# A change to a kernel

A Trainium2 kernel in Tile for eight cores. Each change is traced through the code before it is run; then its result is given, and at the end why.

## The inputs

From the reference program:

~~~python
D_MODEL = 1024
BATCH = 1
SEQ = 256
DEPTH = 1
GRID_W = 64
CTX_LEN = 256
D_MIX = D_MODEL
D_FOURIER = D_MIX // 4
FOURIER_GROUPS = 4
D_FG = D_FOURIER // FOURIER_GROUPS
HEAD_DIM = 64
NA_HEADS = (D_MIX // 2) // HEAD_DIM
D_NA = NA_HEADS * HEAD_DIM
D_CONV = D_MIX - D_FOURIER - D_NA
CONV_WIDTH = 3
D_IN_PROJ = D_FOURIER + 3 * D_NA + 3 * D_CONV
NA_KH = 8
NA_KW = 16
NA_QB = 16
NA_KB = 32
N_GROUPS = 4
EXPERTS_PER_GROUP = 8
N_EXPERTS = N_GROUPS * EXPERTS_PER_GROUP
TOP_K = 2
D_EXPERT = 512
EPS = 1e-6
NEG_INF = -1e30
kernel_name = "hybrid_fourier_natten_shortconv_hmoe_dit"
_drawn_inputs = setup_float32
def setup_float32(seed: int = 0) -> dict:
    key = jax.random.key(0)
    ks = jax.random.split(key, 24)
    d = D_MODEL
    nrm = lambda k, shape, s: jax.random.normal(k, shape, jnp.float32) * s
    return {
        "x": nrm(ks[0], (BATCH, SEQ, d), 1.0),
        "c": nrm(ks[1], (BATCH, d), 1.0),
        "ctx": nrm(ks[2], (BATCH, CTX_LEN, d), 1.0),
        "c_ctx": nrm(ks[3], (d,), 1.0),
        "w_ada": nrm(ks[4], (DEPTH, d, 6 * d), 0.5 * d ** -0.5),
        "b_ada": nrm(ks[5], (DEPTH, 6 * d), 0.02),
        "norm1": 1.0 + nrm(ks[6], (DEPTH, d), 0.05),
        "norm2": 1.0 + nrm(ks[7], (DEPTH, d), 0.05),
        "w_in": nrm(ks[8], (DEPTH, d, D_IN_PROJ), d ** -0.5),
        "w_fourier": nrm(ks[9], (DEPTH, D_FOURIER, D_FOURIER), D_FOURIER ** -0.5),
        "w_conv": nrm(ks[10], (DEPTH, CONV_WIDTH, D_CONV), CONV_WIDTH ** -0.5),
        "rpb": nrm(ks[11], (DEPTH, NA_HEADS, 2 * NA_KH - 1, 2 * NA_KW - 1), 0.1),
        "w_out": nrm(ks[12], (DEPTH, D_MIX, d), D_MIX ** -0.5),
        "w_rg": nrm(ks[13], (DEPTH, d, N_GROUPS), d ** -0.5),
        "b_rg": nrm(ks[14], (DEPTH, N_GROUPS), 0.01),
        "w_re": nrm(ks[15], (DEPTH, d, N_EXPERTS), d ** -0.5),
        "b_re": nrm(ks[16], (DEPTH, N_EXPERTS), 0.01),
        "w_gate": nrm(ks[17], (DEPTH, N_EXPERTS, d, D_EXPERT), d ** -0.5),
        "w_up": nrm(ks[18], (DEPTH, N_EXPERTS, d, D_EXPERT), d ** -0.5),
        "w_down": nrm(ks[19], (DEPTH, N_EXPERTS, D_EXPERT, d), D_EXPERT ** -0.5),
        "norm_final": 1.0 + nrm(ks[20], (d,), 0.05),
    }
def setup_float32(seed=0):
    import zlib
    import numpy as np
    out = dict(_drawn_inputs(seed))
    spreads = {}
    factors = {'norm2': 2.891, 'rpb': 8.0, 'b_rg': 8.0, 'b_re': 5.854}
    for name, (base, spread) in spreads.items():
        noise = np.random.default_rng([zlib.crc32(name.encode()), seed]).standard_normal(out[name].shape)
        drawn = base * np.exp(spread * noise) if base else spread * noise
        out[name] = __import__('jax').numpy.asarray(drawn.astype(out[name].dtype))
    for name, factor in factors.items():
        out[name] = (out[name] * factor).astype(out[name].dtype)
    return out
def setup_inputs():
    return {k: jnp.asarray(v).astype(jnp.bfloat16) for k, v in setup_float32(0).items()}
~~~

## The kernel

This version passes the check below. Parts that the changes do not touch are left out, as marked.

~~~python
import math
import ml_dtypes
import numpy as np
import concourse.bass as bass
import concourse.tile as tile
from concourse import mybir
F = mybir.dt.float32
R = mybir.dt.float32r
I32 = mybir.dt.int32
B = mybir.dt.bfloat16
H = mybir.dt.float16
A = mybir.ActivationFunctionType
Op = mybir.AluOpType
AX = mybir.AxisListType
ET = mybir.EngineType
GROUPS = [list(range(8))]
EPS = 1e-6
CAP = 32
INFLIGHT = 4
EXPSET = "natural_log_exp_and_others"
def input_shard_spec():
    all8 = ("core_a", "core_b", "hbm")
    return {
        "c": (None, all8),
        "c_ctx": (all8,),
        "w_ada": (None, all8, None),
        "w_gate": (None, all8, None, None),
        "w_up": (None, all8, None, None),
        "w_down": (None, all8, None, None),
    }
def _tables():
# ... lines 32 to 39 left out
    start = np.clip(qc - 8, 0, 48)
    valid = (kc[None, :] >= start[:, None]) & (kc[None, :] < start[:, None] + 16)
    vm = valid.astype(np.float64)
    iota = np.tile(np.arange(1.0, CAP + 1.0), (128, 1))
    lims = np.tile(CAP * np.arange(1.0, 8.0), (128, 1))
# ... lines 45 to 58 left out
    tabs = np.concatenate([dft, cs4.reshape(128, 256)], 1)
    return small, tabs.astype(np.float16)
def kernel(tc, ins, outs):
    nc = tc.nc
# ... lines 63 to 68 left out
    V, S, G, PE, SY = nc.vector, nc.scalar, nc.gpsimd, nc.tensor, nc.sync
    with tc.sbuf_pool(name="sb", bufs=1) as sb, tc.psum_pool(name="ps", bufs=4) as pp, tc.manual_schedule(engines={ET.PE, ET.Activation, ET.DVE, ET.SP}):
        share = {'xt': 'g0', 'xg': 'g0', 'ct': 'g1', 'wir': 'g2', 'wi': 'g3', 'xall': 'g3', 'wada': 'g4', 'evA': 'g4', 'xm': 'g5', 'evB': 'g5', 'jk': 'g7', 'pt': 'g7', 'G0': 'g7', 'wA': 'g8', 'yo': 'g8', 'wB': 'g9', 'lga': 'g10', 'pr0': 'g12', 'pr1': 'g13', 'hh': 'g14', 'gbt': 'g15', 'chp': 'g16', 'c3': 'g17', 'pkA': 'g18', 'pkB': 'g19', 'stw': 'g19', 'qT': 'g20', 'Gr': 'g20', 'vtok': 'g21', 'x1q': 'g21', 'dgh': 'g22', 'xsT': 'g22', 'dgl': 'g23', 'x1': 'g23', 'kT': 'g24', 'fdup': 'g28', 'xat': 'g28', 'vT': 'g26', 'wfo': 'g29', 'xa': 'g29', 'fT': 'g31', 'lgp': 'g31', 'si': 'g12', 'he': 'g14', 'heT': 'g15', 'xgx': 'g0', 'G0x': 'g7', 'Grx': 'g20', 'stwx': 'g21', 'six': 'g12', 'hex': 'g25', 'heTx': 'g24', 'g2b': 'g4', 'sel': 'g5', 'x1s': 'g26', 'yin': 'g9', 'fin': 'g2', 'ysl0': 'g16', 'ysl768': 'g17', 'yslx': 'g1', 'ysl512': 'g26', 'x2n': 'g18', 'x2q': 'g23', 'pk': 'g22', 'blkf': 'g13'}
        def T(shape, dt, name):
            return sb.tile(shape, dt, name=name, tag=share.get(name, name))
        turn, default = [0], [None]
        def PS(name, shape=(128, 512), dt=F, tag=None):
            turn[0] += 1
            return pp.tile(list(shape), dt, name=name, tag=tag or default[0] or ("pa", "pb")[turn[0] % 2])
        S.preload_act_table_set(EXPSET)
        c2 = T([128, 2], B, "c2")
        S.dma_start(out=c2[:, 0:1], in_=ins["c"][0].unsqueeze(1), allow_slow_non_contiguous=True)
        S.dma_start(out=c2[:, 1:2], in_=ins["c_ctx"][:].unsqueeze(1), allow_slow_non_contiguous=True)
        small = T([128, 487], B, "small")
        S.dma_start(out=small[:], in_=small_d[:])
# ... lines 84 to 99 left out
        for base, n in ((256, 64), (2048, 32), (768, 64), (1280, 64), (0, 32), (1792, 32), (2304, 32)):
            wi_cols.append((o, n, base))
            o += n
        def load_wi(i):
            o, n, base = wi_cols[i]
            SY.dma_start(out=wi[:, :, o:o + n], in_=wi_src[:, :, bass.ds(pid * n + base, n)])
        def load_x(dst, nm):
            src = ins[nm][0].rearrange("(t p) d -> p t d", p=128)
            for t in range(2):
                SY.dma_start(out=dst[:, t], in_=src[:, t])
        load_x(xt, "x")
        load_x(ct, "ctx")
# ... lines 112 to 131 left out
        for j in range(4):
            for e in range(4):
                for w, name in ((wg, "w_gate"), (wu, "w_up")):
                    src = ins[name][0, e].rearrange("(k p) f -> p k f", p=128)
                    pieces.append((w[:, e, 2 * j:2 * j + 2, :], src[:, 2 * j:2 * j + 2, :]))
        for d0, d1 in ((0, 512), (512, 768), (768, 1024)):
            for m0 in (0, 2):
                for e in range(4):
                    src = ins["w_down"][0, e].rearrange("(m p) d -> p m d", p=128)
                    sl = (slice(None), slice(m0, m0 + 2), slice(d0, d1))
                    pieces.append((wd[:, e][sl], src[sl]))
        dmas = []
        def after(inst, other, why):
            tc.add_manual_dep(inst.ins, other.ins.name, mybir.DependencyInfo(mybir.DependencyClass.Sync, mybir.DependencyReason.DATA), reason=why)
        def order(inst, other):
            tc.add_manual_dep(inst.ins, other.ins.name, mybir.DependencyInfo(mybir.DependencyClass.NoSync, mybir.DependencyReason.DATA), reason="order")
        for j, (dst, src) in enumerate(pieces):
            d = SY.dma_start(out=dst, in_=src)
            depth = INFLIGHT if j < len(pieces) - 16 else 2 * INFLIGHT
            after(d, dmas[j - depth], "pace") if j >= depth else None
            dmas.append(d)
        ones_f = T([128, 16], F, "ones_f")
        V.memset(ones_f[:], 1.0)
        ones_r = T([128, 2], R, "ones_r")
        V.tensor_copy(ones_r[:], ones_f[:, 0:2])
        ones_b = T([128, 128], B, "ones_b")
        V.memset(ones_b[:], 1.0)
        eps = T([128, 1], F, "eps")
        V.memset(eps[:], EPS)
        chp = T([96, 258], R, "chp")
        V.tensor_scalar(out=chp[64:96, 0:258:257], in0=ones_f[64:96, 0:2], scalar1=0.0, scalar2=None, op0=Op.mult)
        probe = T([128, 1], F, "probe")
        V.tensor_copy(probe[:], ones_f[:, bass.ds(pidv, 1)])
        def warm(n):
            b = PS("warm")
            for i in range(n):
                PE.matmul(b[:], ones_b[:], ones_b[:, 0:1].to_broadcast([128, 512]), start=(i == 0), stop=(i == n - 1))
        ce = T([128, 2], F, "ce")
        S.activation(ce[:], c2[:], A.Exp, scale=-1.0)
        V.tensor_scalar(out=ce[:], in0=ce[:], scalar1=1.0, scalar2=None, op0=Op.add)
        V.reciprocal(ce[:], ce[:])
        csb = T([128, 2, 2], B, "csb")
        V.tensor_tensor(out=csb[:, :, 0], in0=ce[:], in1=c2[:], op=Op.mult)
# ... lines 175 to 182 left out
        mga = T([128, 8, 32], F, "mga")
        with tc.collective(replica_groups=GROUPS, shared_outs=[mga[:]], sems=1, stream="s1") as cc:
            (r,) = cc.sems
            cc.remote_dma_broadcast_einops(mga[:], pma[:], remote_sem=r, repeat="R p f -> S p R f")
# ... lines 187 to 196 left out
        for d in late:
            after(d, last_pma, "late")
        ident_f = T([128, 128], F, "ident_f")
        V.tensor_copy(ident_f[:], ident)
# ... lines 201 to 208 left out
        dgl = T([128, 4, 128], B, "dgl")
        def sq_s(t, src):
            S.activation(jk[:, 0], src, A.Square, scale=1.0 / 32, accum_out=ss[:, t:t + 1])
        def inv_rms(v):
            sl = slice(2 * v, 2 * v + 2)
            S.activation(rstd[:, sl], ss[:, sl], A.Ln, bias=eps[:])
            S.activation(rstd[:, sl], rstd[:, sl], A.Exp, scale=-0.5)
        def diag(t):
            V.tensor_scalar(out=dgh[:, t], in0=ident_f[:], scalar1=rstd[:, t:t + 1], scalar2=None, op0=Op.mult)
            V.scalar_tensor_tensor(out=dgl[:, t], in0=ident_f[:], scalar=rstd[:, t:t + 1], in1=dgh[:, t], op0=Op.mult, op1=Op.subtract)
        psT = []
        def transposes(v, src):
            for j in range(4):
                b = PS("psT")
                psT.append(b)
                for k in range(2):
                    for t in range(2):
                        dst = b[:, 256 * k + 128 * t:256 * k + 128 * t + 128]
                        w = src[:, t, 128 * (2 * j + k):128 * (2 * j + k) + 128]
                        PE.matmul(dst, w, dgh[:, 2 * v + t], start=True, stop=False)
                        PE.matmul(dst, w, dgl[:, 2 * v + t], start=False, stop=True)
        mda = T([128, 16, 2], F, "mda")
        a1 = T([128, 8, 2], F, "a1")
        xm = T([128, 8, 512], R, "xm")
        wir = T([128, 8, 320], R, "wir")
        def modx(v, k, eng):
            src = psT[4 * v + k // 2][:, 256 * (k % 2):256 * (k % 2) + 256]
            dst = xm[:, k, 256 * v:256 * v + 256]
            if eng == 0:
                V.tensor_scalar(out=dst, in0=src, scalar1=a1[:, k, v:v + 1], scalar2=mda[:, k, v:v + 1], op0=Op.mult, op1=Op.add)
            else:
                S.activation(dst, src, A.Identity, scale=a1[:, k, v:v + 1], bias=mda[:, k, v:v + 1])
        def conv_w(i, eng):
            o, n, _ = wi_cols[i]
            return eng(wir[:, :, o:o + n], wi[:, :, o:o + n])
        sq_s(0, xt[:, 0])
        V.scalar_tensor_tensor(out=jk[:, 1], in0=xt[:, 1], scalar=1.0 / 1024, in1=xt[:, 1], op0=Op.mult, op1=Op.mult, accum_out=ss[:, 1:2])
        inv_rms(0)
        diag(0)
        diag(1)
        vec = T([128, 64], F, "vec")
        V.tensor_copy(vec[:], psv[:])
        V.tensor_scalar(out=vec[:, 8:16], in0=vec[:, 8:16], scalar1=1.0, scalar2=None, op0=Op.add)
        transposes(0, xt)
        sq_s(2, ct[:, 0])
# ... lines 254 to 258 left out
        V.tensor_reduce(out=mda[:].rearrange("p m v -> p (m v)"), in_=mga[:].rearrange("p r c -> p c r"), axis=AX.X, op=Op.add)
        V.tensor_tensor(out=mda[:], in0=mda[:], in1=vec[:, 0:16].unsqueeze(2).to_broadcast([128, 16, 2]), op=Op.add)
        V.tensor_tensor(out=a1[:], in0=mda[:, 8:16], in1=vec[:, 48:56].unsqueeze(2).to_broadcast([128, 8, 2]), op=Op.mult)
# ... lines 262 to 282 left out
        for v in range(2):
            for k in range(8):
                PE.matmul(p2[:, 256 * v:256 * v + 256], wir[:, k, 96:224], xm[:, k, 256 * v:256 * v + 256], start=(k == 0 and v == 0), stop=(k == 7 and v == 1), skip_group_check=True)
        for k in range(8):
            PE.matmul(p3[0:96, 0:256], wir[:, k, 224:320], xm[:, k, 0:256], start=(k == 0), stop=(k == 7))
        S.activation(qT[:], p1[0:64, 0:256], A.Copy, scale=0.125)
        S.copy(kT[:, 0:256], p2[0:64, 0:256])
        V.tensor_copy(kT[:, 256:512], p2[0:64, 256:512])
        S.copy(vT[64:128], p2[64:128])
        idr = T([128, 128], R, "idr")
        G.tensor_copy(idr[:], ident)
        i2r = T([32, 128], R, "i2r")
        i32 = ident[0:32, 0:32].unsqueeze(1).to_broadcast([32, 2, 32])
        G.tensor_copy(i2r[:, 0:64].rearrange("p (a q) -> p a q", a=2), i32)
        G.tensor_scalar(out=i2r[:, 64:128].rearrange("p (a q) -> p a q", a=2), in0=i32, scalar1=-1.0, scalar2=None, op0=Op.mult)
        vadd = T([128, 64], B, "vadd")
        G.tensor_scalar(out=vadd[:], in0=vmask, scalar1=-1.0, scalar2=1e30, op0=Op.add, op1=Op.mult)
# ... lines 300 to 324 left out
        for t in range(2):
            PE.matmul(pss[t][:, 0:256], perm, bias[:, 2 - 2 * t:6 - 2 * t, :].rearrange("p r c -> p (r c)"), start=True, stop=False, skip_group_check=True)
            PE.matmul(pss[t][:, 0:256], qT[:, 128 * t:128 * t + 128], kT[:, 0:256], start=False, stop=False, skip_group_check=True)
            PE.matmul(pss[t][:, 256:512], qT[:, 128 * t:128 * t + 128], kT[:, 256:512], start=False, stop=True, skip_group_check=True)
            mx.append(T([128, 1], F, f"mx{t}"))
            sm.append(T([128, 1], F, f"sm{t}"))
            pr.append(T([128, 512], R, f"pr{t}"))
            dgr.append(T([128, 128], R, f"dgr{t}"))
        S.copy(hh[64:96], p3[64:96, 0:256])
        S.activation(gbt[0:32], p3[32:64, 0:256], A.Copy, scale=0.125)
        V.tensor_copy(fT[:], p3[0:32, 0:256])
        psvv = PS("psvv")
# ... lines 337 to 339 left out
        for h in range(2):
            PE.matmul(psfe[:, 64 * h:64 * h + 64], fT[:, 0:128], i2r[:, 0:64], start=True, stop=False)
            PE.matmul(psfe[:, 64 * h:64 * h + 64], fT[:, 128:256], i2r[:, 64 * h:64 * h + 64], start=False, stop=True)
        psm2 = PS("psm2")
        for m in range(32):
# ... lines 345 to 347 left out
        for t in range(2):
            V.tensor_reduce(out=mx[t][:], in_=pss[t][:], axis=AX.X, op=Op.max, negate=True)
            S.activation(pr[t][:], pss[t][:], A.Exp, bias=mx[t][:], accum_out=sm[t][:])
        wcf = T([96, 3], F, "wcf")
        wdg = T([96, 3, 32], R, "wdg")
        order(G.tensor_copy(wcf[64:96], wcv[64:96]), bias_done)
        for w in range(3):
            wdg_done = G.tensor_scalar(out=wdg[64:96, w], in0=ident[64:96, 64:96], scalar1=wcf[64:96, w:w + 1], scalar2=None, op0=Op.mult)
        pkA = T([96, 256], H, "pkA")
        V.tensor_tensor(out=chp[64:96, 1:257], in0=p1[64:96, 0:256], in1=hh[64:96], op=Op.mult)
        for t in range(2):
            V.reciprocal(sm[t][:], sm[t][:])
            V.tensor_scalar(out=dgr[t][:], in0=ident_f[:], scalar1=sm[t][:], scalar2=None, op0=Op.mult)
        pmb = T([128, 40], F, "pmb")
        V.tensor_reduce(out=pmb[:], in_=psm2[:, 0:80].rearrange("p (a h) -> p a h", h=2), axis=AX.X, op=Op.add)
        mgb = T([128, 8, 40], F, "mgb")
        with tc.collective(replica_groups=GROUPS, shared_outs=[mgb[:]], sems=1, stream="s3") as cc:
            (r,) = cc.sems
            cc.remote_dma_broadcast_einops(mgb[:], pmb[:], remote_sem=r, repeat="R p f -> S p R f")
# ... lines 367 to 369 left out
        fdup = T([128, 128], R, "fdup")
        S.copy(fdup[:], psfe[:, 0:128])
        pt = T([128, 4, 256], R, "pt")
        psp = [PS("psp"), PS("psp")]
        psf = PS("psf")
        pso = PS("pso")
        for t in range(2):
# ... lines 377 to 379 left out
            V.tensor_copy(pt[:, 0:2, 128 * t:128 * t + 128], psp[t][:, 0:256].rearrange("p (k q) -> p k q", k=2))
            S.copy(pt[:, 2:4, 128 * t:128 * t + 128], psp[t][:, 256:512].rearrange("p (k q) -> p k q", k=2))
        pcv = PS("pcv")
        for w in range(3):
            PE.matmul(pcv[0:32, 0:256], wdg[64:96, w], chp[64:96, w:w + 256], start=(w == 0), stop=(w == 2))
        psfv = psf[:].rearrange("p (h w n) -> p w n h", h=2, w=2)
        S.copy(pkA[0:32].rearrange("p (n h) -> p n h", h=2), psfv[0:32, 0])
        S.copy(pkA[32:64].rearrange("p (n h) -> p n h", h=2), psfv[32:64, 1])
        for t in range(2):
            for kt in range(4):
                PE.matmul(pso[0:64, 128 * t:128 * t + 128], vtok[:, kt, :], pt[:, kt, 128 * t:128 * t + 128], start=(kt == 0), stop=(kt == 3))
        V.tensor_tensor(out=pkA[64:96], in0=pcv[0:32, 0:256], in1=gbt[0:32], op=Op.mult)
        evA = T([96, 8, 256], H, "evA")
        with tc.collective(replica_groups=GROUPS, shared_outs=[evA[:]], sems=1, stream="s4") as cc:
            (r,) = cc.sems
            cc.remote_dma_broadcast_einops(evA[:], pkA[:], remote_sem=r, repeat="R p f -> S p R f")
# ... lines 396 to 398 left out
        evB = T([64, 8, 256], H, "evB")
        with tc.collective(replica_groups=GROUPS, shared_outs=[evB[:]], sems=1, stream="s2") as cc:
            (r,) = cc.sems
            cc.remote_dma_broadcast_einops(evB[:], pkB[:], remote_sem=r, repeat="R p f -> S p R f")
# ... lines 403 to 407 left out
        wfT = T([128, 2, 2, 128], B, "wfT")
        S.copy(wfT[:].rearrange("p a b j -> p (a b) j"), psw[:])
        psw2 = PS("psw2")
        for a in range(2):
            for b in range(2):
                PE.matmul(psw2[:, 128 * a:128 * a + 128], wfT[:, a, b, :], wo_f[:, b, :], start=(b == 0), stop=(b == 1))
        wfo = T([128, 256], R, "wfo")
        S.copy(wfo[:], psw2[:, 0:256])
        wA = T([96, 8, 128], H, "wA")
        wAv = wA[0:64].rearrange("p (t r) d -> p r t d", t=2)
        for j in range(2):
            psw3 = PS("psw3")
            for i in range(2):
                PE.matmul(psw3[0:64, 256 * i:256 * i + 256], cs4[:, 64 * (2 * j + i):64 * (2 * j + i) + 64], wfo[:], start=True, stop=True)
            S.copy(wAv[:, 2 * j:2 * j + 2], psw3[0:64].rearrange("p (r t d) -> p r t d", r=2, t=2))
        wB = T([64, 8, 128], H, "wB")
        order(G.tensor_scalar(out=wA[64:96], in0=wo_c[64:96], scalar1=8.0, scalar2=None, op0=Op.mult), wdg_done)
        order(G.tensor_copy(wB[:], wo_a[:]), wdg_done)
        xs = T([128, 2, 128], B, "xs")
# ... lines 427 to 430 left out
        xsT = T([128, 256], F, "xsT")
        S.copy(xsT[:], psx[:].rearrange("p t q -> p (t q)"))
        mdb = T([128, 40], F, "mdb")
        V.tensor_reduce(out=mdb[:], in_=mgb[:].rearrange("p r c -> p c r"), axis=AX.X, op=Op.add)
        V.tensor_tensor(out=mdb[:, 0:32], in0=mdb[:, 0:32], in1=vec[:, 16:48], op=Op.add)
        V.tensor_tensor(out=mdb[:, 32:40], in0=mdb[:, 32:40], in1=bsp[:], op=Op.add)
# ... lines 437 to 442 left out
        V.tensor_scalar(out=a2[:], in0=own[:, 2:3], scalar1=1.0, scalar2=own[:, 4:5], op0=Op.add, op1=Op.mult)
        wra = T([128, 36], F, "wra")
        V.tensor_scalar(out=wra[:], in0=wro[:], scalar1=a2[:], scalar2=None, op0=Op.mult)
        shl = T([128, 2, 8], B, "shl")
        V.tensor_copy(shl[:, 0], mdb[:, 32:40])
        V.tensor_tensor(out=shl[:, 1], in0=mdb[:, 32:40], in1=shl[:, 0], op=Op.subtract)
        psh = PS("psh")
        for h in range(2):
            for k in range(8):
                for o, w in ((0, wrg), (4, wre)):
                    n = w.shape[2]
                    PE.matmul(psh[:, o:o + n], shl[:, h, k:k + 1].to_broadcast([128, 128]), w[:, k, :], start=(k == 0 and h == 0 and o == 0), stop=False, skip_group_check=True)
        PE.matmul(psh[:, 0:36], ones_b[0:1, :], brt[:], start=False, stop=True, skip_group_check=True)
        base = T([128, 36], F, "base")
        S.copy(base[:], psh[:, 0:36])
        warm(9)
        psmx = PS("psmx")
        for r8 in range(8):
            PE.matmul(psmx[:, 0:256], wA[:, r8, :], evA[:, r8, :], start=(r8 == 0), stop=False)
        for r8 in range(8):
            PE.matmul(psmx[:, 0:256], wB[:, r8, :], evB[:, r8, :], start=False, stop=(r8 == 7))
        x1 = T([128, 256], F, "x1")
        V.scalar_tensor_tensor(out=x1[:], in0=psmx[:, 0:256], scalar=g1, in1=xsT[:], op0=Op.mult, op1=Op.add)
        x1q = T([128, 256], R, "x1q")
        S.activation(x1q[:], x1[:], A.Square, scale=1.0 / 32)
        xa = T([128, 256], B, "xa")
        V.tensor_scalar(out=xa[:], in0=x1[:], scalar1=a2[:], scalar2=None, op0=Op.mult)
        psl = PS("psl")
        for t in range(2):
            PE.matmul(psl[:, 64 * t:64 * t + 36], x1[:, 128 * t:128 * t + 128], wra[:], start=True, stop=True)
        for t in range(2):
            PE.matmul(psl[:, 64 * t + 36:64 * t + 38], x1q[:, 128 * t:128 * t + 128], ones_r[:, 0:2], start=True, stop=True)
        lgp = T([128, 74], F, "lgp")
        V.tensor_copy(lgp[:].rearrange("p (t c) -> p t c", t=2), psl[:, 0:128].rearrange("p (t c) -> p t c", t=2)[:, :, 0:37])
        lga = T([128, 8, 74], F, "lga")
        with tc.collective(replica_groups=GROUPS, shared_outs=[lga[:]], sems=1, stream="s5") as cc:
            (r,) = cc.sems
            cc.remote_dma_broadcast_einops(lga[:], lgp[:], remote_sem=r, repeat="R p f -> S p R f")
            cc.wait_inc(r, 16, acquire=[lga[:]])
        psa = PS("psa", (128, 2, 128), B)
        for t in range(2):
            PE.transpose(psa[:, t, :], xa[:, 128 * t:128 * t + 128], ident)
        xat = T([128, 256], B, "xat")
        S.copy(xat[:], psa[:].rearrange("p t d -> p (t d)"))
        xall = T([128, 8, 256], B, "xall")
        with tc.collective(replica_groups=GROUPS, shared_outs=[xall[:]], sems=1, stream="s6") as cc:
            (r,) = cc.sems
            cc.remote_dma_broadcast_einops(xall[:], xat[:], remote_sem=r, repeat="R p f -> S p R f")
            cc.wait_inc(r, 16, acquire=[xall[:]])
        g2s = T([128, 2, 8], B, "g2s")
        V.tensor_copy(g2s[:, 0], mdb[:, 24:32])
        V.tensor_tensor(out=g2s[:, 1], in0=mdb[:, 24:32], in1=g2s[:, 0], op=Op.subtract)
        g2b = T([128, 1024], F, "g2b")
        for j in range(2):
            psg2 = PS("psg2")
            for i in range(4):
                for h in range(2):
                    PE.matmul(psg2[:, 128 * i:128 * i + 128], g2s[:, h, 4 * j + i:4 * j + i + 1].to_broadcast([128, 128]), ident, start=(h == 0), stop=(h == 1))
            S.copy(g2b[:, 512 * j:512 * j + 512], psg2[:])
        sel = T([128, 1024], B, "sel")
        G.memset(sel[:], 0.0)
        sel_done = G.tensor_copy(sel[:, bass.ds(pidg * 128, 128)], ident)
        nfb = T([128, 256], B, "nfb")
        for q in range(4):
            tail = (G.dma_start(out=nfb[32 * q:32 * q + 32], in_=ins["norm_final"][256 * q:256 * q + 256].unsqueeze(0).to_broadcast([32, 256])))
            order(tail, sel_done)
        mod4 = T([128, 32], F, "mod4")
        V.tensor_reduce(out=mod4[:], in_=ident.rearrange("p (c q) -> p q c", c=4), axis=AX.X, op=Op.add)
        blk = T([128, 4], F, "blk")
        V.tensor_reduce(out=blk[:], in_=ident.rearrange("p (e q) -> p e q", e=4), axis=AX.X, op=Op.add)
        blkf = T([128, 128], F, "blkf")
        V.tensor_copy(blkf[:].rearrange("p (c q) -> p c q", c=4), mod4[:].unsqueeze(1).to_broadcast([128, 4, 32]))
        mod16 = T([128, 16], F, "mod16")
        V.tensor_reduce(out=mod16[:], in_=ident.rearrange("p (r a) -> p a r", r=8), axis=AX.X, op=Op.add)
        sums = T([128, 2, 32], B, "sums")
        V.memset(sums[:], 0.0)
        for h in range(2):
            V.tensor_copy(sums[:, h, 16 * h:16 * h + 16], mod16[:])
        x1s = T([128, 2, 256], B, "x1s")
        V.tensor_copy(x1s[:, 0].rearrange("p (h s a) -> p s h a", h=2, s=8), x1[:].rearrange("p (s h a) -> p s h a", s=8, h=2))
        V.tensor_tensor(out=x1s[:, 1].rearrange("p (h s a) -> p s h a", h=2, s=8), in0=x1[:].rearrange("p (s h a) -> p s h a", s=8, h=2), in1=x1s[:, 0].rearrange("p (h s a) -> p s h a", h=2, s=8), op=Op.subtract)
        psq = [PS(f"psq{j}", tag="pb") for j in range(4)]
        default[0] = "pa"
        for c in range(4):
            for h in range(2):
                for i in range(2):
                    PE.matmul(psq[c][:, 256 * h:256 * h + 256], x1s[:, i, 128 * h:128 * h + 128], sel[:, 256 * c:256 * c + 256], start=(h == 0 and i == 0), stop=False, skip_group_check=True)
        L = T([128, 2, 37], F, "L")
        V.tensor_reduce(out=L[:].rearrange("p t c -> p (t c)"), in_=lga[:].rearrange("p r c -> p c r"), axis=AX.X, op=Op.add)
        rs2 = T([128, 2], F, "rs2")
        S.activation(rs2[:], L[:, :, 36], A.Ln, bias=eps[:])
        S.activation(rs2[:], rs2[:], A.Exp, scale=-0.5)
        lg = T([128, 2, 36], F, "lg")
        gm = T([128, 2], F, "gm")
        gs = T([128, 2], F, "gs")
        gk = T([128, 2, 4], F, "gk")
        em = T([128, 2, 32], F, "em")
        t8 = T([128, 2, 8], F, "t8")
        dd = T([128, 2, 9], F, "dd")
        for t in range(2):
            V.scalar_tensor_tensor(out=lg[:, t], in0=L[:, t, 0:36], scalar=rs2[:, t:t + 1], in1=base[:], op0=Op.mult, op1=Op.add)
        V.tensor_reduce(out=gm[:], in_=lg[:, :, 0:4], axis=AX.X, op=Op.max)
        V.tensor_tensor(out=dd[:, :, 0:4], in0=lg[:, :, 0:4], in1=gm[:].unsqueeze(2).to_broadcast([128, 2, 4]), op=Op.subtract)
        V.tensor_scalar(out=gk[:], in0=dd[:, :, 0:4], scalar1=0.0, scalar2=-1e30, op0=Op.is_lt, op1=Op.mult)
        V.tensor_tensor(out=em[:].rearrange("p t (g e) -> p t g e", g=4), in0=lg[:, :, 4:36].rearrange("p t (g e) -> p t g e", g=4), in1=gk[:].unsqueeze(3).to_broadcast([128, 2, 4, 8]), op=Op.add)
        for t in range(2):
            V.max(out=t8[:, t], in_=em[:, t])
        msk = T([128, 2, 4], B, "msk")
        eml = em[:, :, bass.ds(pidv * 4, 4)]
        V.tensor_tensor(out=msk[:], in0=eml, in1=t8[:, :, 1:2].to_broadcast([128, 2, 4]), op=Op.is_ge)
        warm(10)
        psn = PS("psn")
        PE.matmul(psn[:, 0:4], upper, msk[:, 0], start=True, stop=True)
        PE.matmul(psn[:, 4:8], upper, msk[:, 1], start=True, stop=False)
        PE.matmul(psn[:, 4:8], ones_b[:], msk[:, 0], start=False, stop=True)
        for t in range(2):
            PE.matmul(psn[0:1, 8:12], ones_b[:, 0:1], msk[:, t], start=(t == 0), stop=(t == 1))
        V.tensor_tensor(out=dd[:, :, 4:8], in0=eml, in1=t8[:, :, 0:1].to_broadcast([128, 2, 4]), op=Op.subtract)
        V.tensor_tensor(out=dd[:, :, 8:9], in0=t8[:, :, 1:2], in1=t8[:, :, 0:1], op=Op.subtract)
        ex = T([128, 2, 9], F, "ex")
        S.activation(ex[:], dd[:], A.Exp)
        S.preload_act_table_set("silu_and_others")
        pos = T([128, 2, 4], F, "pos")
        V.scalar_tensor_tensor(out=pos[:], in0=psn[:, 0:8].rearrange("p (t e) -> p t e", t=2), scalar=1.0, in1=msk[:], op0=Op.add, op1=Op.mult)
        w1 = T([128, 2], F, "w1")
        cmb = T([128, 2, 4], B, "cmb")
        def onehots():
            G0 = T([128, 2, 4, CAP], B, "G0")
            Gr = T([128, 2, 4, CAP], B, "Gr")
            V.tensor_tensor(out=G0[:].rearrange("p t e s -> p (t e) s"), in0=iota.unsqueeze(1).to_broadcast([128, 8, CAP]), in1=pos[:].rearrange("p t e -> p (t e)").unsqueeze(2).to_broadcast([128, 8, CAP]), op=Op.is_equal)
            V.tensor_tensor(out=Gr[:].rearrange("p t e s -> p t (e s)"), in0=G0[:].rearrange("p t e s -> p t (e s)"), in1=rs2[:].unsqueeze(2).to_broadcast([128, 2, 4 * CAP]), op=Op.mult)
            return G0, Gr
        def gather(Gr):
            xg = T([128, 8, 128], B, "xg")
            for kk in range(2):
                psx2 = PS("psx2", tag="pa")
                for j in range(4):
                    for t in range(2):
                        PE.matmul(psx2[:, 128 * j:128 * j + 128], xall[:, 4 * kk + j, 128 * t:128 * t + 128], Gr[:, t].rearrange("p e s -> p (e s)"), start=(t == 0), stop=(t == 1))
                n = 4 - 2 * kk
                V.tensor_tensor(out=xg[:, 4 * kk:4 * kk + n, :], in0=psx2[:, 0:128 * n].rearrange("p (k s) -> p k s", k=n), in1=sh2[:, 4 * kk:4 * kk + n].unsqueeze(2).to_broadcast([128, n, 128]), op=Op.add)
                for j in range(n, 4):
                    S.activation(xg[:, 4 * kk + j, :], psx2[:, 128 * j:128 * j + 128], A.Identity, bias=sh2[:, 4 * kk + j:4 * kk + j + 1])
            return xg
        def slots(G0):
            psg = PS("psg", (128, 2, 128), B, tag="pa")
            psws = PS("psws", tag="pa")
            for t in range(2):
                PE.transpose(psg[:, t, :], G0[:, t].rearrange("p e s -> p (e s)"), ident)
            for t in range(2):
                PE.matmul(psws[:, 0:4], G0[:, t].rearrange("p e s -> p (e s)"), cmb[:, t], start=(t == 0), stop=(t == 1))
            stw = T([128, 256], B, "stw")
            S.copy(stw[:].rearrange("p (h s a) -> p s h a", h=2, s=8), psg[:].rearrange("p t (s h a) -> p (t s) h a", h=2, a=16))
            wsl = T([128, 1], F, "wsl")
            wsj = T([128, 4], F, "wsj")
            V.scalar_tensor_tensor(out=wsj[:], in0=psws[:, 0:4], scalar=1.0, in1=blk[:], op0=Op.mult, op1=Op.mult, accum_out=wsl[:])
            return stw, wsl
        def gate_up(xg):
            psG, psU = PS("psG", tag="pa"), PS("psU", tag="pa")
            for k in range(8):
                for e in range(4):
                    for ps_, w in ((psG, wg), (psU, wu)):
                        PE.matmul(ps_[CAP * e:CAP * e + CAP, :], xg[:, k, CAP * e:CAP * e + CAP], w[:, e, k, :], start=(k == 0), stop=(k == 7), skip_group_check=True)
            return psG, psU
        def hidden(psG, psU, wsl):
            si = T([128, 512], F, "si")
            S.activation(si[:], psG[:], A.Silu)
            he = T([128, 512], B, "he")
            V.scalar_tensor_tensor(out=he[:], in0=si[:], scalar=wsl[:], in1=psU[:], op0=Op.mult, op1=Op.mult)
            return he
        def transposed(he):
            psh_ = PS("pshT", (128, 4, 128), B, tag="pa")
            for m in range(4):
                PE.transpose(psh_[:, m, :], he[:, 128 * m:128 * m + 128], ident)
            heT = T([128, 4, 128], B, "heT")
            V.tensor_copy(heT[:].rearrange("p m s -> p (m s)"), psh_[:].rearrange("p m s -> p (m s)"))
            return heT
        def down(psy, heT, d0, d1, m):
            for e in range(4):
                PE.matmul(psy[CAP * e:CAP * e + CAP, 0:d1 - d0], heT[:, m, CAP * e:CAP * e + CAP], wd[:, e, m, d0:d1], start=(m == 0), stop=(m == 3), skip_group_check=True)
        def scatter(psy, stw, d0, d1):
            ysl = T([128, d1 - d0], B, f"ysl{d0}")
            V.tensor_tensor(out=ysl[:], in0=psy[:, 0:d1 - d0], in1=g2b[:, d0:d1], op=Op.mult)
            for c in range(d0 // 256, d1 // 256):
                for h in range(2):
                    PE.matmul(psq[c][:, 256 * h:256 * h + 256], stw[:, 128 * h:128 * h + 128], ysl[:, 256 * c - d0:256 * c - d0 + 256], start=False, stop=True, skip_group_check=True)
            for c in range(d0 // 256, d1 // 256):
                S.copy(yo[:, 512 * c:512 * c + 256], psq[c][:, 0:256])
                V.tensor_copy(yo[:, 512 * c + 256:512 * c + 512], psq[c][:, 256:512])
        G0, Gr = onehots()
        nmax = T([1, 1], F, "nmax")
        V.tensor_reduce(out=nmax[:], in_=psn[0:1, 8:12], axis=AX.X, op=Op.max)
        warm(4)
        xg = gather(Gr)
        V.tensor_reduce(out=gs[:], in_=ex[:, :, 0:4], axis=AX.X, op=Op.add)
        V.scalar_tensor_tensor(out=w1[:], in0=ex[:, :, 8], scalar=1.0, in1=gs[:], op0=Op.add, op1=Op.mult)
        V.reciprocal(w1[:], w1[:])
        for t in range(2):
            V.scalar_tensor_tensor(out=cmb[:, t], in0=ex[:, t, 4:8], scalar=w1[:, t:t + 1], in1=msk[:, t], op0=Op.mult, op1=Op.mult)
        stw, wsl = slots(G0)
        nge = T([1, 7], F, "nge")
        V.tensor_scalar(out=nge[:], in0=lims, scalar1=nmax[:], scalar2=None, op0=Op.is_lt)
        nrd = T([1, 1], F, "nrd")
        V.tensor_reduce(out=nrd[:], in_=nge[:], axis=AX.X, op=Op.add)
        nri = T([1, 1], I32, "nri")
        V.tensor_copy(nri[:], nrd[:])
        psG, psU = gate_up(xg)
        he = hidden(psG, psU, wsl)
        nr = nc.values_load(nri[0:1, 0:1], engines=mybir.ALL_ENGINES, min_val=0, max_val=7)
        with tc.If(nr > 0):
            with tc.For_i(0, nr, 1):
                V.tensor_scalar(out=pos[:], in0=pos[:], scalar1=-float(CAP), scalar2=None, op0=Op.add)
                with tc.For_i(0, 4, 1) as e:
                    own_e = bass.ds(e, 1)
                    G0x = T([128, 2, CAP], B, "G0x")
                    Grx = T([128, 2, CAP], B, "Grx")
                    V.tensor_tensor(out=G0x[:], in0=iota.unsqueeze(1).to_broadcast([128, 2, CAP]), in1=pos[:, :, own_e].to_broadcast([128, 2, CAP]), op=Op.is_equal)
                    V.tensor_tensor(out=Grx[:], in0=G0x[:], in1=rs2[:].unsqueeze(2).to_broadcast([128, 2, CAP]), op=Op.mult)
                    psx2 = PS("psx2x", tag="pa")
                    for k in range(8):
                        for t in range(2):
                            PE.matmul(psx2[:, CAP * k:CAP * k + CAP], xall[:, k, 128 * t:128 * t + 128], Grx[:, t], start=(t == 0), stop=(t == 1))
                    xgx = T([128, 8, CAP], B, "xgx")
                    V.tensor_tensor(out=xgx[:], in0=psx2[:, 0:8 * CAP].rearrange("p (k s) -> p k s", k=8), in1=sh2.unsqueeze(2).to_broadcast([128, 8, CAP]), op=Op.add)
                    psg = PS("psgx", (128, 2, 128), B, tag="pa")
                    psws = PS("pswsx", tag="pa")
                    for t in range(2):
                        PE.transpose(psg[0:CAP, t, :], G0x[:, t], ident)
                    for t in range(2):
                        PE.matmul(psws[0:CAP, 0:1], G0x[:, t], cmb[:, t, own_e], start=(t == 0), stop=(t == 1))
                    stwx = T([CAP, 256], B, "stwx")
                    S.copy(stwx[:].rearrange("p (h s a) -> p s h a", h=2, s=8), psg[0:CAP].rearrange("p t (s h a) -> p (t s) h a", h=2, a=16))
                    wslx = T([CAP, 1], F, "wslx")
                    V.tensor_copy(wslx[:], psws[0:CAP, 0:1])
                    psG, psU = PS("psGx", tag="pa"), PS("psUx", tag="pa")
                    for k in range(8):
                        for ps_, w in ((psG, wg), (psU, wu)):
                            PE.matmul(ps_[0:CAP, :], xgx[:, k, :], w[:, own_e, k, :].rearrange("p o f -> p (o f)"), start=(k == 0), stop=(k == 7))
                    six = T([CAP, 512], F, "six")
                    S.activation(six[:], psG[0:CAP], A.Silu)
                    hex_ = T([CAP, 512], B, "hex")
                    V.scalar_tensor_tensor(out=hex_[:], in0=six[:], scalar=wslx[:], in1=psU[0:CAP], op0=Op.mult, op1=Op.mult)
                    psh_ = PS("pshTx", (128, 4, CAP), B, tag="pa")
                    for m in range(4):
                        PE.transpose(psh_[:, m, :], hex_[:, 128 * m:128 * m + 128], ident[0:CAP, 0:CAP])
                    heTx = T([128, 4, CAP], B, "heTx")
                    V.tensor_copy(heTx[:], psh_[:])
                    yslx = T([CAP, 1024], B, "yslx")
                    for dh in range(2):
                        psy = PS("psyx", tag="pa")
                        for m in range(4):
                            PE.matmul(psy[0:CAP, :], heTx[:, m, :], wd[:, own_e, m, 512 * dh:512 * dh + 512].rearrange("p o f -> p (o f)"), start=(m == 0), stop=(m == 3))
                        V.tensor_tensor(out=yslx[:, 512 * dh:512 * dh + 512], in0=psy[0:CAP, :], in1=g2b[0:CAP, 512 * dh:512 * dh + 512], op=Op.mult)
                    for c in range(4):
                        for h in range(2):
                            PE.matmul(psq[c][:, 256 * h:256 * h + 256], stwx[:, 128 * h:128 * h + 128], yslx[:, 256 * c:256 * c + 256], start=False, stop=False, skip_group_check=True)
        S.preload_act_table_set(EXPSET)
        heT = transposed(he)
        yo = T([128, 2048], B, "yo")
        for d0, d1 in ((0, 512), (512, 768), (768, 1024)):
            psy = PS(f"psy{d0}")
            for m in range(4):
                down(psy, heT, d0, d1, m)
            scatter(psy, stw, d0, d1)
        yin = T([128, 2048], B, "yin")
        with tc.collective(replica_groups=GROUPS, shared_outs=[yin[:]], sems=3, stream="s7") as cc:
            cuts = ((0, 1024), (1024, 1536), (1536, 2048))
            for r, (c0, c1) in zip(cc.sems, cuts):
                cc.remote_dma_broadcast_einops(yin[:, c0:c1], yo[:, c0:c1], remote_sem=r, rearrange="R (S a) f -> S (R a) f")
            for r, (c0, c1) in zip(cc.sems, cuts):
                cc.wait_inc(r, 16, acquire=[yin[:, c0:c1]])
        psyy = PS("psyy", tag="pa")
        for c in range(4):
            for h in range(2):
                PE.matmul(psyy[32 * c:32 * c + 32, 0:256], sums[:, h], yin[:, 512 * c + 256 * h:512 * c + 256 * h + 256], start=(h == 0), stop=(h == 1), skip_group_check=True)
        x2q = T([128, 256], B, "x2q")
        xss = T([128, 1], F, "xss")
        S.activation(x2q[:], psyy[:, 0:256], A.Square, scale=1.0 / 32, accum_out=xss[:])
        x2n = T([128, 256], F, "x2n")
        V.tensor_tensor(out=x2n[:], in0=psyy[:, 0:256], in1=nfb[:], op=Op.mult)
        psz = PS("psz", tag="pa")
        PE.matmul(psz[:, 0:1], blkf[:], xss[:], start=True, stop=True)
        fs = T([128, 1], F, "fs")
        S.activation(fs[:], psz[:, 0:1], A.Ln, bias=eps[:])
        S.activation(fs[:], fs[:], A.Exp, scale=-0.5)
        pk = T([128, 256], B, "pk")
        V.tensor_scalar(out=pk[:], in0=x2n[:], scalar1=fs[:], scalar2=None, op0=Op.mult)
        fin = T([128, 8, 256], B, "fin")
        with tc.collective(replica_groups=GROUPS, shared_outs=[fin[:]], sems=4, stream="s8") as cc:
            for c in range(4):
                cc.remote_dma_broadcast_einops(fin[32 * c:32 * c + 32], pk[32 * c:32 * c + 32], remote_sem=cc.sems[c], repeat="R p f -> S p R f")
            for c in range(4):
                cc.wait_inc(cc.sems[c], 16, acquire=[fin[32 * c:32 * c + 32]])
        ov = outs[0][0].rearrange("(r q) (c d) -> c q r d", q=32, c=4)
        for c in range(4):
            (SY if c % 2 == 0 else S).dma_start(out=ov[c], in_=fin[32 * c:32 * c + 32])
~~~

## The check

Each version is built for the chip and then run in the instruction-level simulator with its race detector on. The run must end, and the outputs must be finite and agree with the reference within bounds. A version can fail by a data race, a semaphore race, a deadlock, NaN or inf, wrong values, a read of memory that it has not written, or a refusal by the build. The simulator fills memory that was never written with NaN and refuses most reads of bytes that still belong to an earlier tile. Tile gives a tile its slot at its first write; tiles of one tag take their slots in the order in which the code first writes them, while other ready work may be reordered; a deadlock over slots is found when the kernel is built.

## Change 1, to the kernel above

~~~diff
--- before.py
+++ after.py
@@ -628,7 +628,7 @@
                     PE.matmul(psq[c][:, 256 * h:256 * h + 256], stw[:, 128 * h:128 * h + 128], ysl[:, 256 * c - d0:256 * c - d0 + 256], start=False, stop=True, skip_group_check=True)
             for c in range(d0 // 256, d1 // 256):
                 S.copy(yo[:, 512 * c:512 * c + 256], psq[c][:, 0:256])
-                V.tensor_copy(yo[:, 512 * c + 256:512 * c + 512], psq[c][:, 256:512])
+                V.tensor_copy(yo2[:], psq[c][:, 256:512])
         G0, Gr = onehots()
         nmax = T([1, 1], F, "nmax")
         V.tensor_reduce(out=nmax[:], in_=psn[0:1, 8:12], axis=AX.X, op=Op.max)
@@ -699,6 +699,7 @@
         S.preload_act_table_set(EXPSET)
         heT = transposed(he)
         yo = T([128, 2048], B, "yo")
+        yo2 = sb.tile([128, 256], B, name="yo2")
         for d0, d1 in ((0, 512), (512, 768), (768, 1024)):
             psy = PS(f"psy{d0}")
             for m in range(4):
~~~

### Trace

1. Hunk one, inside `scatter`: the DVE copy of the right half of `psq[c]` changes its destination from `yo[:, 512 * c + 256:512 * c + 512]` to `yo2[:]`. It touches SBUF tiles `yo` and `yo2` and PSUM tiles `psq[0..3]`, tag "pb". Hunk two, after `yo = T(...)`: a new tile `yo2`, [128, 256] bf16, 512 bytes per partition, from pool `sb` with `bufs=1`. `T` is bypassed, so no `share` entry applies.

2. Name and tag of `yo2`. `scatter` is a nested function called in the loop after `yo2 = sb.tile(...)`, so the closure name is bound by the first call. The default tag is the variable name, here `yo2`; no `share` value or other printed tile has it. Growth is 512 bytes per partition, small, and the total cannot be formed with lines left out.

3. Legality of the new operand. `V.tensor_copy(yo2[:], psq[c][:, 256:512])` reads fp32 PSUM, [128, 256], and writes bf16 SBUF, [128, 256]. Shapes match, and the Vector engine may read PSUM at any element-aligned address. The output is in SBUF, so the 4-byte PSUM write rule does not apply.

4. Repeated writes of `yo2`. The loop calls `scatter` with (0,512), giving c = 0 and 1; (512,768), giving c = 2; (768,1024), giving c = 3. Four copies write the same 512 bytes. Is that a race? All four are on one engine, DVE, whose queue is strict FIFO, and Tile tracks write-after-write on a tile. Nothing reads `yo2`. No race is seen, and the one slot has one tile, so no slot wait arises.

5. Who now writes `yo`? With c = 0 `S.copy(yo[:, 0:256], ...)`; c = 1 columns 512:768; c = 2 columns 1024:1280; c = 3 columns 1536:1792. Columns 256:512, 768:1024, 1280:1536 and 1792:2048 have no writer under the name `yo`. The tile's other printed uses are only its declaration and the send.

6. Who reads those columns? `cc.remote_dma_broadcast_einops(yin[:, c0:c1], yo[:, c0:c1], remote_sem=r, rearrange="R (S a) f -> S (R a) f")` with cuts (0,1024), (1024,1536), (1536,2048). The first cut spans columns 0 to 1023 and so includes 256:512 and 768:1024. Every cut includes at least one column block without a writer.

7. What do the bytes hold? `share` gives `'yo': 'g8'` and `'wA': 'g8'`. `wA` is [96, 8, 128] fp16: 2048 bytes per partition on partitions 0 to 95. `yo` is 2048 bf16, 4096 bytes. With `bufs=1` both start in one slot sized to the larger. Columns 256:512 are bytes 512 to 1023, and columns 768:1024 are bytes 1536 to 2047: both lie over `wA` data on partitions 0 to 95. On partitions 96 to 127 nothing printed wrote them. Columns 1280:1536 and 1792:2048 are bytes 2560 to 3071 and 3584 to 4095, beyond `wA`; no other printed `share` entry names g8.

8. Does the slot handover make those bytes legal? `yo` takes the slot at its first write, `S.copy(yo[:, 0:256], ...)`, after `wA` is released. That grants the slot but writes only 256 columns. The read of bytes 512 to 1023 by the first send is of `yo`'s range, yet the bytes were last written as `wA`. By the stated check, most reads of bytes that still belong to an earlier tile are refused, and never-written memory is NaN.

9. Could NaN or wrong values be met first? If the send were allowed, `yin` would carry fp16 weights read as bf16 and, from partitions 96 to 127, NaN; `sums` contracts all 128 partitions, so `psyy` would become NaN for h = 1. That is downstream of the send, which itself reads the unwritten bytes. The refusal at the read comes earlier.

10. Could the collective's waits be disturbed? Its sends still depend on the `S.copy` writes of each range, and `wait_inc(r, 16, ...)` is unchanged for each of the three semaphores. The removed DVE writes take their dependency with them, but there is no longer a DVE write of `yo` to race with. The next `scatter` matmuls use other `psq[c]`, so PSUM order is untouched: `psq[c]` is read by ScalarE and then DVE, each tracked by the same tile.

11. Weighing. The fault is certain on every schedule: half of `yo` has no writer, and the first send of columns 0:1024 reads it while those bytes are `wA`'s leftovers or unwritten. A NaN result is the second possibility, should the read pass. The forecast is a refused read of memory not written by its tile.

Verdict before the run: it reads memory that it has not written, or goes out of bounds (chance of passing: 2 in 100).

### Result

The version read memory that it had not written, or went out of bounds.

~~~text
concourse.bass_interp.WorkerFailure: Worker process crashed during simulation: 2 (exit code 1), 4 (exit code 1), 5 (exit code 1), 6 (exit code 1), 7 (exit code 1), 8 (exit code 1)
Worker 2 raised RuntimeError: Attempt to read data for sbuf tensor yo_1132 (id: 145) accessed memory that's potentially conflicting with
- wA_634 (line 73, id: 82)
(The other workers' errors are in this exception's `raised`, and on stderr.)
~~~

## Trying a fix

Steps 5, 7 and 8 found this: the message on worker 2 reports a read of `yo_1132` (id 145) over bytes of `wA_634` (id 82), tag g8. A repair that keeps `yo2` as the stage must give each unwritten quarter of `yo` its staged data before `yo2` is rewritten; a second copy in `scatter` does both.

~~~diff
--- before.py
+++ after.py
@@ -630,4 +630,5 @@
                 S.copy(yo[:, 512 * c:512 * c + 256], psq[c][:, 0:256])
                 V.tensor_copy(yo2[:], psq[c][:, 256:512])
+                V.tensor_copy(yo[:, 512 * c + 256:512 * c + 512], yo2[:])
         G0, Gr = onehots()
         nmax = T([1, 1], F, "nmax")
~~~

The four added copies write columns 256:512, 768:1024, 1280:1536 and 1792:2048, so with the ScalarE copies all 2048 columns have a writer before the sends. The new risk is the reuse of the single `yo2`: a read after a write and a write after a read, both on DVE and both tracked by Tile. The second copy is bf16 to bf16 and exact. No tile is added to a build that already reached simulation, so little weighs against passing. Chance of passing: 96 in 100.

The patched version passed the check.

The run confirms that every sent column of `yo` now has a writer in time and that one `yo2` may be reused; the patched version was not run on a chip. The patch cures the fault. It gives up keeping DVE's writes out of `yo`, and adds a second DVE copy per block. The first cause's "each unwritten quarter of `yo`" is false: each of the four blocks is 256 of 2048 columns, an eighth.

## Why change 1 failed

The rule comes from the check: most reads of bytes that still belong to an earlier tile are refused, this send's among them, and the slot that `yo` gains at its first write does not make its unwritten columns readable. Before the change, `V.tensor_copy(yo[:, 512 * c + 256:512 * c + 512], ...)` wrote those columns. A chip would be harmed too: the right half of the sums is discarded and leftovers go to the peers, whatever the checker says (not run).

The trace in hindsight. The forecast was right; steps 5 to 8 decided it and hold. Step 9 is imprecise: "from partitions 96 to 127, NaN". The rearrange `R (S a) f -> S (R a) f` gives each receiver 16 source partitions, so in the first cut only receivers 6 and 7 take from 96 to 127; the others take `wA` data. NaN in every core's own `psyy` would come from columns 1280:1536 and 1792:2048, beyond `wA`, provided that no left-out line wrote there. The result confirms the order that step 9 gives and step 11 forecasts: the read is refused before any NaN is met. The patched version has no such NaN source, since all of `yo` is written.

To carry over. When a copy's destination is renamed, list every later reader of the old tile, here a collective send, and check that each column it reads still has a writer, especially where a tag shares the slot with an earlier tile.
